# A change to a kernel

A Trainium2 kernel in Tile for eight cores. Each change is traced through the code before it is run; then its result is given, and at the end why.

## The inputs

From the reference program:

~~~python
D_MODEL = 1024
BATCH = 1
SEQ = 1024
DEPTH = 1
GRID_W = 64
CTX_LEN = 256
DA_HEADS = 4
DA_HEAD_DIM = 64
DA_V_DIM = 2 * DA_HEAD_DIM
DA_WIDTH = DA_HEADS * DA_V_DIM
HG_HEADS = 4
HG_HEAD_DIM = 128
HG_WIDTH = HG_HEADS * HG_HEAD_DIM
MIX_WIDTH = DA_WIDTH + HG_WIDTH
IN_WIDTH = 3 * DA_WIDTH + 5 * HG_WIDTH
SPLITS = (DA_WIDTH, 2 * DA_WIDTH, 3 * DA_WIDTH, 3 * DA_WIDTH + HG_WIDTH,
          3 * DA_WIDTH + 2 * HG_WIDTH, 3 * DA_WIDTH + 3 * HG_WIDTH, 3 * DA_WIDTH + 4 * HG_WIDTH)
CTX_KV_END = 3 * DA_WIDTH + 3 * HG_WIDTH
CTX_SPLITS = (DA_WIDTH, 2 * DA_WIDTH, 2 * DA_WIDTH + HG_WIDTH, 2 * DA_WIDTH + 2 * HG_WIDTH)
CHUNK = 64
Q_BLOCK = 128
N_EXPERTS = 16
CAPACITY_FACTOR = 2
EXPERT_FF = 1024
ROPE_THETA = 10000.0
NORM_EPS = 1e-6
kernel_name = "hybrid_diffattn_hgrn2_ecmoe_dit_layer"
_drawn_inputs = setup_float32
def setup_float32(seed: int = 0) -> dict:
    key = jax.random.key(0)
    ks = jax.random.split(key, 24)
    D = D_MODEL
    def nrm(k, shape, scale):
        return jax.random.normal(k, shape, jnp.float32) * scale
    return {
        "x": nrm(ks[0], (BATCH, SEQ, D), 1.0),
        "c": nrm(ks[1], (BATCH, D), 1.0),
        "ctx": nrm(ks[2], (BATCH, CTX_LEN, D), 1.0),
        "c_ctx": nrm(ks[3], (D,), 1.0),
        "w_ada": nrm(ks[4], (DEPTH, D, 6 * D), 0.5 * D ** -0.5),
        "b_ada": nrm(ks[5], (DEPTH, 6 * D), 0.02),
        "norm_pre_mix": 1.0 + nrm(ks[6], (DEPTH, D), 0.05),
        "norm_post_mix": 1.0 + nrm(ks[7], (DEPTH, D), 0.05),
        "norm_pre_ffn": 1.0 + nrm(ks[8], (DEPTH, D), 0.05),
        "norm_post_ffn": 1.0 + nrm(ks[9], (DEPTH, D), 0.05),
        "w_in": nrm(ks[10], (DEPTH, D, IN_WIDTH), D ** -0.5),
        "da_lambda_q1": nrm(ks[11], (DEPTH, DA_HEAD_DIM), 0.1),
        "da_lambda_k1": nrm(ks[12], (DEPTH, DA_HEAD_DIM), 0.1),
        "da_lambda_q2": nrm(ks[13], (DEPTH, DA_HEAD_DIM), 0.1),
        "da_lambda_k2": nrm(ks[14], (DEPTH, DA_HEAD_DIM), 0.1),
        "da_subln": 1.0 + nrm(ks[15], (DEPTH, DA_V_DIM), 0.05),
        "hg_lower_bound": nrm(ks[16], (DEPTH + 1, 2, HG_WIDTH), 0.5),
        "hg_norm": 1.0 + nrm(ks[17], (DEPTH, HG_HEAD_DIM), 0.05),
        "w_out": nrm(ks[18], (DEPTH, MIX_WIDTH, D), MIX_WIDTH ** -0.5),
        "w_router": nrm(ks[19], (DEPTH, D, N_EXPERTS), D ** -0.5),
        "w_gate": nrm(ks[20], (DEPTH, N_EXPERTS, D, EXPERT_FF), D ** -0.5),
        "w_up": nrm(ks[21], (DEPTH, N_EXPERTS, D, EXPERT_FF), D ** -0.5),
        "w_down": nrm(ks[22], (DEPTH, N_EXPERTS, EXPERT_FF, D), EXPERT_FF ** -0.5),
    }
def setup_float32(seed=0):
    import zlib
    import numpy as np
    out = dict(_drawn_inputs(seed))
    spreads = {}
    factors = {'norm_post_ffn': 3.816,
     'da_lambda_k1': 2.731,
     'da_lambda_q2': 3.598,
     'da_lambda_k2': 4.412,
     'da_subln': 2.896}
    for name, (base, spread) in spreads.items():
        noise = np.random.default_rng([zlib.crc32(name.encode()), seed]).standard_normal(out[name].shape)
        drawn = base * np.exp(spread * noise) if base else spread * noise
        out[name] = jnp.asarray(drawn.astype(out[name].dtype))
    for name, factor in factors.items():
        out[name] = (out[name] * factor).astype(out[name].dtype)
    return out
def setup_inputs():
    return {k: jnp.asarray(v).astype(jnp.bfloat16) for k, v in setup_float32(0).items()}
~~~

## The kernel

This version passes the check below. Parts that the changes do not touch are left out, as marked.

~~~python
import numpy as np
import ml_dtypes
from concourse import mybir
import concourse.bass as bass
from concourse.kernels.custom_comms.mesh import (
    tile_mesh_allgather_device,
    tile_mesh_alltoall_device,
)
dt = mybir.dt
Alu = mybir.AluOpType
AF = mybir.ActivationFunctionType
AX = mybir.AxisListType
F16, F32, BF = dt.float16, dt.float32, dt.bfloat16
RG = [list(range(8))]
# ... lines 15 to 22 left out
def _tables():
# ... lines 24 to 35 left out
    ident = np.eye(128)
# ... lines 37 to 45 left out
    c16 = np.concatenate([ident, perm, tri, iot], 1).astype(np.float16)
    return rope, ropeq, sgn2, mask, c16, ident.astype(np.float32), ident.astype(ml_dtypes.bfloat16)
def kernel(tc, ins, outs):
    nc = tc.nc
    V, A, G, T = nc.vector, nc.scalar, nc.gpsimd, nc.tensor
# ... lines 51 to 56 left out
    sgn_d = nc.inline_tensor(sgn_np, name="sgn_c")
    mask_d = nc.inline_tensor(mask_np, name="mask_c")
    c16_d = nc.inline_tensor(c16_np, name="c16_c")
    id32_d = nc.inline_tensor(id32_np, name="id32_c")
    idb_d = nc.inline_tensor(idb_np, name="idb_c")
    from contextlib import ExitStack
    with ExitStack() as st:
        P = st.enter_context(tc.sbuf_pool(name="persist", bufs=1))
        W = st.enter_context(tc.sbuf_pool(name="wts", bufs=1, side="right"))
        PS = st.enter_context(tc.psum_pool(name="ps", bufs=2))
        def big(name, dtype=F32):
            n = 1536 if dtype == F32 else 3072
            return PS.tile([128, n], dtype, name=name, tag="big")
        def small(name, dtype=F32):
            n = 512 if dtype == F32 else 1024
            return PS.tile([128, n], dtype, name=name, tag="s")
        def after(d, ev):
            tc.add_manual_dep(
                d.ins, ev.ins.name, mybir.DependencyInfo(mybir.DependencyClass.Sync, mybir.DependencyReason.DATA), reason="order"
            )
        def rsqrt(out, ss, scale, tmp):
            A.activation(tmp, ss, AF.Ln, bias=eps[:, 0:1], scale=scale)
            A.activation(out, tmp, AF.Exp, scale=-0.5)
        c16 = P.tile([128, 512], F16, name="c16")
        id32 = P.tile([128, 128], F32, name="id32")
        idb = P.tile([128, 128], BF, name="idb")
        sgn = P.tile([128, 4], F32, name="sgn")
        eps = P.tile([128, 1], F32, name="eps")
        ones16 = P.tile([128, 128], BF, name="ones16")
        rows = P.tile([84, 128], BF, name="rows")
        cols = P.tile([128, 84], F32, name="cols")
        ident, perm, tri, iot = (c16[:, i * 128 : (i + 1) * 128] for i in range(4))
        A.preload_act_table_set("natural_log_exp_and_others")
        V.memset(eps[:], EPS)
        V.memset(ones16[:], 1.0)
        phA = ExitStack()
        phI = ExitStack()
        A0 = phI.enter_context(tc.sbuf_pool(name="pI", bufs=1, side="right"))
        phX = ExitStack()
        X0 = phX.enter_context(tc.sbuf_pool(name="pX", bufs=1))
        cin = X0.tile([128, 2], BF, name="cin")
        nc.scalar.dma_start(out=cin[:, 0:1], in_=ins["c"][0, bass.ds(pid * 128, 128)].unsqueeze(1))
        nc.scalar.dma_start(out=cin[:, 1:2], in_=ins["c_ctx"][bass.ds(pid * 128, 128)].unsqueeze(1))
        xown = P.tile([128, 1024], BF, name="xown")
# ... lines 101 to 113 stand in the diff
            out=rows[82:84, :],
            in_=ins["hg_lower_bound"].rearrange("l d x -> l (d x)")[:, bass.ds(dr * 512 + hd * 128, 128)],
        )
        nc.gpsimd.dma_start(out=sgn[:], in_=sgn_d.rearrange("d p f -> p d f")[:, bass.ds(dr, 1), :].rearrange("p d f -> p (d f)"))
        junk = P.tile([128, 1024], BF, name="junk")
        wv = ins["w_in"][0].rearrange("(k p) x -> p k x", p=128)
        win = {}
        late = []
        def winload(n, off):
            win[n] = A0.tile([128, 8, 128], BF, name="w_" + n)
# ... lines 124 to 129 stand in the diff
        nc.sync.dma_start(out=id32[:], in_=id32_d[:, :])
        wr = P.tile([128, 8, 16], BF, name="wr")
        nc.sync.dma_start(out=wr[:], in_=ins["w_router"][0].rearrange("(k p) x -> p k x", p=128))
        def sigmoid_chain(dst, src, scale=-1.0):
            A.activation(dst, src, AF.Exp, scale=scale)
            V.tensor_scalar(out=dst, in0=dst, scalar1=1e18, scalar2=None, op0=Alu.min)
            A.activation(dst, dst, AF.Ln, bias=1.0)
            A.activation(dst, dst, AF.Exp, scale=-1.0)
        csg = X0.tile([128, 2], F32, name="csg")
        cs16 = A0.tile([128, 2], F16, name="cs16")
        sigmoid_chain(csg[:], cin[:])
        V.tensor_tensor(out=cs16[:], in0=csg[:], in1=cin[:], op=Alu.mult)
        ssx = P.tile([128, 2], F32, name="ssx")
        rx = P.tile([128, 2], F32, name="rx")
        rt = P.tile([128, 2], F32, name="rt")
        xro = X0.tile([128, 1024], F16, name="xro")
        xco = X0.tile([32, 1024], F16, name="xco")
        V.memset(ssx[:], 1.0)
        A.activation(junk[:], xown[:], AF.Square, accum_out=ssx[:, 0:1])
        j2 = X0.tile([32, 1024], BF, name="junk2")
        V.tensor_tensor_reduce(
            out=j2[:], in0=xcown[:], in1=xcown[:], scale=1.0, scalar=0.0, op0=Alu.mult, op1=Alu.add, accum_out=ssx[0:32, 1:2],
        )
# ... lines 153 to 161 stand in the diff
                k = h * 4 + k4
# ... lines 163 to 195 stand in the diff
            V.tensor_tensor(out=gs1[:, c], in0=gs1[:, c], in1=cols[:, 0:8], op=Alu.mult)
# ... lines 197 to 219 stand in the diff
        late.append(nc.sync.dma_start(out=wvi[:, :, 0:128], in_=wv[:, :, bass.ds(hd * 128 + 1024, 128)]))
        late.append(nc.sync.dma_start(out=wvi[:, :, 128:256], in_=wv[:, :, bass.ds(hd * 128 + 2560, 128)]))
        rope = A0.tile([128, 2, 1024], F16, name="rope")
        late.append(nc.sync.dma_start(out=rope[:], in_=rope_d[:, :, :]))
        ropeq = A0.tile([128, 2, 512], F16, name="ropeq")
        late.append(nc.sync.dma_start(out=ropeq[:], in_=ropeq_d.rearrange("d p c t -> p d c t")[:, bass.ds(dr, 1)].rearrange("p d c t -> p (d c) t")))
        late.append(winload("hq", hd * 128 + 3072))
        wa2 = W.tile([128, 8192], BF, name="wa2", tag="w_gate0")
        late.append(nc.sync.dma_start(out=wa2[:, 0:4096], in_=ins["w_ada"][0, bass.ds(pid * 128, 128), 2048:6144]))
        wg_in = A0.tile([128, 8, 512], BF, name="wg_in")
        late.append(nc.sync.dma_start(out=wg_in[:], in_=wv[:, :, 3584:4096]))
        def wload(pool, n, e_, tag=None):
            w_ = pool.tile([128, 8, 1024], BF, name=f"{n}{e_}", tag=tag or f"{n}{e_}")
            src = ins["w_out"][0] if n == "w_out" else ins[n][0, e_]
            src = src.rearrange("(k p) f -> p k f", p=128)
            for q_ in range(2):
                i_ = nc.sync.dma_start(out=w_[:, 4 * q_ : 4 * q_ + 4], in_=src[:, 4 * q_ : 4 * q_ + 4])
                late.append(i_)
            return w_
        wo = wload(W, "w_out", 0)
        for i_ in late:
            after(i_, ev)
        phX.close()
        SEG = ((0, 512), (512, 512), (1024, 256))
        H0 = phA.enter_context(tc.sbuf_pool(name="pH", bufs=1, reuse_waits="tile"))
        def mm(ps, w, lo, n, ks=range(8)):
            for k in ks:
                for o in range(0, n, 512):
                    w_ = min(512, n - o)
                    T.matmul(ps[:, o : o + w_], lhsT=w[:, k, :], rhs=hT[:, k, lo + o : lo + o + w_], start=(k == 0), stop=(k == 7))
        msk = H0.tile([128, 512], dt.uint16, name="msk")
        nc.gpsimd.dma_start(out=msk[:], in_=mask_d.rearrange("d p f -> p d f")[:, bass.ds(dr, 1), :].rearrange("p d f -> p (d f)"))
        zps, kps = big("zps"), big("kps")
        for ks in (range(4), range(4, 8)):
            mm(zps, win["f"], 0, 1280, ks)
            mm(kps, win["k"], 0, 1280, ks)
        lbc = P.tile([128, 3], F32, name="lbc")
        V.tensor_tensor(out=lbc[:, 0:1], in0=cols[:, 83:84], in1=cols[:, 82:83], op=Alu.subtract)
        A.activation(lbc[:, 0:1], lbc[:, 0:1], AF.Exp)
        V.tensor_scalar(out=lbc[:, 0:1], in0=lbc[:, 0:1], scalar1=1e18, scalar2=1.0, op0=Alu.min, op1=Alu.add)
        V.reciprocal(out=lbc[:, 0:1], in_=lbc[:, 0:1])
        V.tensor_scalar(out=lbc[:, 1:2], in0=lbc[:, 0:1], scalar1=-1.0, scalar2=1.0, op0=Alu.mult, op1=Alu.add)
        V.tensor_scalar(out=lbc[:, 2:3], in0=lbc[:, 0:1], scalar1=1.0, scalar2=-1.0, op0=Alu.mult, op1=Alu.add)
        e = H0.tile([128, 1284], F32, name="e", tag="f32", bufs=3)[:, 0:1280]
# ... lines 264 to 266 left out
        A.activation(kraw[:], kps[:, 256:1280], AF.Copy)
        V.tensor_copy(out=kT[:, 0:256], in_=kps[:, 0:256])
        lf = H0.tile([128, 1284], F32, name="lf", tag="f32", bufs=3)[:, 0:1280]
        A.activation(lf[:], e[:], AF.Ln, bias=lbc[:, 0:1], scale=lbc[:, 1:2])
        kk = H0.tile([128, 1280], F16, name="kk")
# ... lines 272 to 274 left out
        V.tensor_scalar(out=lfs[:, 2:1282], in0=lf[:], scalar1=-5.4, scalar2=sgn[:, 0:1], op0=Alu.max, op1=Alu.mult)
# ... lines 276 to 278 left out
        V.tensor_tensor_scan(out=E[:], data0=lfs[:, bass.ds(1 - dr, 1282)], data1=zero[:, 0:1].to_broadcast([128, 1282]), initial=0.0, op0=Alu.add, op1=Alu.add)
        G.tensor_scalar(out=kk[:], in0=e[:], scalar1=lbc[:, 2:3], scalar2=lbc[:, 1:2], op0=Alu.mult, op1=Alu.add)
        qps = small("qps")
        hTq = hT[:, :, 256:1280].rearrange("p k (j t) -> p k j t", t=128)
# ... lines 283 to 285 left out
        A.activation(qraw[:], qps[:, 0:512], AF.Copy)
        def rope_apply(dst, raw, cs, sn):
            pr = small("pr")
# ... lines 289 to 292 left out
            G.tensor_tensor(out=t2[:], in0=raw, in1=cs, op=Alu.mult)
            V.tensor_tensor(out=dst, in0=t1[:], in1=t2[:], op=Alu.add)
# ... lines 295 to 299 left out
        for g5 in range(2):
            pv = big("pv")
            for i in range(5):
                for k in range(8):
                    tt = g5 * 5 + i
                    T.matmul(pv[:, i * 256 : i * 256 + 256], lhsT=hT[:, k, tt * 128 : tt * 128 + 128], rhs=wvi[:, k, :], start=(k == 0), stop=(k == 7))
            A.activation(vi[:, g5 * 5 : g5 * 5 + 5, :].rearrange("p a b -> p (a b)"), pv[:, 0:1280], AF.Copy)
        hqps = big("hqps")
        mm(hqps, win["hq"], 256, 1024)
        hq = H0.tile([128, 1024], F16, name="hq")
        A.activation(hq[:], hqps[:, 0:1024], AF.Copy)
        pm2 = small("pm2")
        for ch in range(16, 48):
            T.matmul(pm2[:, ch - 16 : ch - 15], lhsT=wa2[:, (ch - 16) * 128 : (ch - 15) * 128], rhs=cs16[:, 0:1], start=True, stop=True)
        modB = A0.tile([128, 32], F32, name="modB")
        modBall = A0.tile([128, 8, 32], F32, name="modBall")
        V.tensor_copy(out=modB[:], in_=pm2[:, 0:32])
        tile_mesh_allgather_device(tc, modBall[:], modB[:], "R p f -> S p R f", replica_groups=RG)
        mB = P.tile([128, 32], F32, name="mB")
        V.tensor_reduce(out=mB[:], in_=modBall[:].rearrange("p r x -> p x r"), axis=AX.X, op=Alu.add)
        V.tensor_tensor(out=mB[:], in0=mB[:], in1=cols[:, 48:80], op=Alu.add)
        wt = {("w_gate", 0): wload(W, "w_gate", 0)}
        sg = P.tile([128, 512], F16, name="sg")
        pg = small("pg")
        for h in range(4):
            for k in range(8):
                T.matmul(pg[:, h * 128 : h * 128 + 128], lhsT=wg_in[:, k, h * 128 : h * 128 + 128], rhs=hTo[:, k, :], start=(k == 0), stop=(k == 7))
        sgt = H0.tile([128, 512], F32, name="sgt")
        sigmoid_chain(sgt[:], pg[:])
        V.scalar_tensor_tensor(out=sg[:], in0=sgt[:], scalar=cols[:, 81:82], in1=pg[:], op0=Alu.mult, op1=Alu.mult)
        lam = P.tile([128, 4], F32, name="lam")
        lt = P.tile([128, 2, 64], F32, name="lt")
        V.tensor_tensor(out=lt[:], in0=lamr[:, 0:4:2, :], in1=lamr[:, 1:4:2, :], op=Alu.mult)
        V.tensor_reduce(out=lam[:, 0:2], in_=lt[:], axis=AX.X, op=Alu.add)
        A.activation(lam[:, 0:2], lam[:, 0:2], AF.Exp)
        V.tensor_tensor(out=lam[:, 2:3], in0=lam[:, 1:2], in1=lam[:, 0:1], op=Alu.subtract)
        V.tensor_scalar(out=lam[:, 2:3], in0=lam[:, 2:3], scalar1=-0.2, scalar2=None, op0=Alu.add)
        sub8 = P.tile([128, 1], F32, name="sub8")
        V.tensor_scalar(out=sub8[:], in0=cols[:, 80:81], scalar1=0.8, scalar2=None, op0=Alu.mult)
        phI.close()
        W2 = st.enter_context(tc.sbuf_pool(name="wts2", bufs=1, side="right", reuse_waits="tile"))
        wt[("w_up", 0)] = wload(W2, "w_up", 0)
        wt[("w_down", 0)] = wload(W2, "w_down", 0)
        sda = P.tile([128, 8, 64], F16, name="sda")
        rda = P.tile([128, 8, 64], F16, name="rda")
        def attend(i):
            dg = []
            Ps = []
            for sub in range(2):
                sps = big("sps")
                r0 = 64 * sub
                for lo, n in SEG:
                    T.matmul(sps[:, lo : lo + n], lhsT=qT[r0 : r0 + 64, i * 128 : i * 128 + 128], rhs=kT[r0 : r0 + 64, lo : lo + n], start=True, stop=True)
                mx = H0.tile([128, 1], F32, name="mx", tag="mx", bufs=3)
                V.tensor_reduce(out=mx[:], in_=sps[:, 0:1280], axis=AX.X, op=Alu.max)
                nm = H0.tile([128, 1], F32, name="nm", tag="nm", bufs=3)
                V.tensor_scalar(out=nm[:], in0=mx[:], scalar1=-0.125, scalar2=None, op0=Alu.mult)
                p16 = H0.tile([128, 1280], F16, name="p16", tag="p16", bufs=4)
                sm = H0.tile([128, 1], F32, name="sm", tag="sm", bufs=4)
                A.activation(p16[:], sps[:, 0:1280], AF.Exp, bias=nm[:, 0:1], scale=0.125, accum_out=sm[:])
                V.reciprocal(out=sm[:], in_=sm[:])
                if sub == 1:
                    V.tensor_tensor(out=sm[:], in0=sm[:], in1=lam[:, 2:3], op=Alu.mult)
                d_ = H0.tile([128, 128], F16, name="dg", tag="dg", bufs=4)
                V.tensor_scalar(out=d_[:], in0=ident, scalar1=sm[:, 0:1], scalar2=None, op0=Alu.mult)
                dg.append(d_)
                Ps.append(p16)
            aT = H0.tile([128, 1280], F16, name="aT", tag="aT", bufs=2)
            for lo, n in SEG:
                aps = small("aps")
                for o in range(0, n, 128):
                    for sub in range(2):
                        T.matmul(aps[:, o : o + 128], lhsT=Ps[sub][:, lo + o : lo + o + 128], rhs=dg[sub][:], start=(sub == 0), stop=(sub == 1))
                if lo == 512:
                    V.tensor_copy(out=aT[:, lo : lo + n], in_=aps[:, 0:n])
                else:
                    A.activation(aT[:, lo : lo + n], aps[:, 0:n], AF.Copy)
# ... lines 377 to 383 stand in the diff
            A.activation(osq_[:], oda[:], AF.Square)
            pn = small("pn")
            T.matmul(pn[:], lhsT=ones16[:], rhs=osq_[:], start=True, stop=True)
            rn = H0.tile([128, 512], F32, name="rn")
            rsqrt(rn[:], pn[:], 1.0 / 128, rn[:])
            V.scalar_tensor_tensor(out=sda[:].rearrange("p a b -> p (a b)"), in0=oda[:], scalar=sub8[:, 0:1], in1=rn[:], op0=Alu.mult, op1=Alu.mult)
            tile_mesh_alltoall_device(tc, rda[:], sda[:], replica_groups=RG)
        r3 = lambda a: a.rearrange("p (n c) -> p n c", c=32)
        El = r3(E[:, 257:1281])
        prv = H0.tile([128, 32], F32, name="prv")
        end = H0.tile([128, 32], F32, name="end")
        ectx = H0.tile([128, 1], F32, name="ectx")
        gch = H0.tile([128, 32], F32, name="gch")
        kw = H0.tile([128, 1280], F16, name="kw")
        V.tensor_copy(out=prv[:], in_=E[:, bass.ds(dr * 33 + 256, 993)][:, 0:993:32])
        V.tensor_copy(out=end[:], in_=E[:, bass.ds(288 - dr * 31, 993)][:, 0:993:32])
        V.tensor_copy(out=ectx[:], in_=E[:, bass.ds(256 - dr * 255, 1)])
        x32 = H0.tile([128, 1284], F32, name="x32", tag="f32", bufs=3)[:, 0:1024]
        xw = H0.tile([128, 1280], F16, name="xw", tag="xw", bufs=2)
        A.activation(xw[:, 0:256], E[:, 1:257], AF.Exp, bias=ectx[:, 0:1], scale=-1.0)
        V.tensor_tensor(out=r3(x32[:]), in0=end[:].unsqueeze(2).to_broadcast([128, 32, 32]), in1=El, op=Alu.subtract)
        A.activation(xw[:, 256:1280], x32[:], AF.Exp)
        V.tensor_tensor(out=kw[:], in0=kk[:], in1=xw[:], op=Alu.mult)
        V.tensor_tensor(out=gch[:], in0=end[:], in1=prv[:], op=Alu.subtract)
        A.activation(gch[:], gch[:], AF.Exp)
        gct = H0.tile([128, 32], F32, name="gct")
        V.tensor_scalar(out=gct[:], in0=gch[:, ::-1], scalar1=sgn[:, 1:2], scalar2=None, op0=Alu.mult)
        V.scalar_tensor_tensor(out=gct[:], in0=gch[:], scalar=sgn[:, 2:3], in1=gct[:], op0=Alu.mult, op1=Alu.add)
        kTok = H0.tile([128, 10, 128], F16, name="kTok")
        for g in range(2):
            pk = small("pk", F16)
            for i in range(5):
                T.transpose(pk[:, i * 128 : i * 128 + 128], kw[:, (g * 5 + i) * 128 : (g * 5 + i) * 128 + 128], ident)
            V.tensor_copy(out=kTok[:, g * 5 : g * 5 + 5, :].rearrange("p a b -> p (a b)"), in_=pk[:, 0:640])
        Sall = H0.tile([128, 32, 128], F16, name="Sall")
        ps0 = small("ps0")
        for i in range(2):
            T.matmul(ps0[:, 0:128], lhsT=kTok[:, i, :], rhs=vi[:, i, 128:256], start=(i == 0), stop=(i == 1))
        V.tensor_copy(out=Sall[:, bass.ds(31 * dr, 1), :].rearrange("p a b -> p (a b)"), in_=ps0[:, 0:128])
        pdS = H0.tile([128, 8, 4, 128], F16, name="pdS")
        for g in range(2):
            for j in range(4):
                pd = small("pd")
                for i in range(4):
                    r0, tt = 32 * j, 2 + g * 4 + i
                    T.matmul(pd[:, i * 128 : i * 128 + 128], lhsT=kTok[r0 : r0 + 32, tt, :], rhs=vi[r0 : r0 + 32, tt, 128:256], start=True, stop=True, tile_position=(r0, 0))
                A.activation(pdS[:, g * 4 : g * 4 + 4, j, :], pd[:].rearrange("p (a b) -> p a b", b=128), AF.Copy)
        pdf = pdS[:].rearrange("p a b c -> p (a b) c")
        nslot = [m + dr * (31 - 2 * m) for m in range(32)]
        at = lambda t_, m: t_[:, bass.ds(nslot[m], 1), :].rearrange("p a b -> p (a b)")
        for m in range(31):
            V.scalar_tensor_tensor(out=at(Sall, m + 1), in0=at(Sall, m), scalar=gct[:, m : m + 1], in1=at(pdf, m), op0=Alu.mult, op1=Alu.add)
        qx = H0.tile([128, 1024], F16, name="qx", tag="kq")
        x32b = H0.tile([128, 1284], F32, name="x32", tag="f32", bufs=3)[:, 0:1024]
# ... lines 438 to 462 stand in the diff
        vr32 = H0.tile([32, 128], F32, name="vr32")
        vr16 = H0.tile([32, 128], F16, name="vr16")
        V.tensor_copy(out=vr32[:], in_=pvr[0:32, 0:128])
        V.tensor_copy(out=vr16[:], in_=pvr[0:32, 0:128])
        DP = st.enter_context(tc.tile_pool(name="rows_d", bufs=1, space=bass.MemoryType.DRAM))
        d32 = DP.tile([8, 128], F32, name="d32")
        d16 = DP.tile([32, 128], F16, name="d16")
        nc.gpsimd.dma_start(out=d32[:, :], in_=vr32[0:8, :])
        nc.gpsimd.dma_start(out=d16[:, :], in_=vr16[:, :])
        for i in range(4):
# ... lines 473 to 483 stand in the diff
            T.transpose(pxo[:, k * 128 : k * 128 + 128], xown[:, k * 128 : k * 128 + 128], idb[:])
        A.activation(xoT, pxo[:], AF.Copy)
        plg = small("plg")
# ... lines 487 to 497 stand in the diff
        scT = H0.tile([128, 1024], F16, name="scT")
        G.memset(scT[:], 0.0)
        for g in range(2):
            pq = small("pq")
            for i in range(4):
                b = (g * 4 + i) * 128
                T.matmul(pq[:, i * 128 : i * 128 + 128], lhsT=en[:, b : b + 128], rhs=ep[:, b : b + 128], start=True, stop=True)
            V.copy_predicated(out=scT[:, g * 512 : g * 512 + 512], mask=msk[:], data=pq[:])
        attend(2)
        attend(3)
        attend_end()
        shg = P.tile([128, 8, 128], F16, name="shg")
        rhg = P.tile([128, 8, 128], F16, name="rhg")
        for g in range(2):
            pO = small("pO")
            for i in range(4):
                blk = g * 4 + i
                T.matmul(pO[:, i * 128 : i * 128 + 128], lhsT=vi[:, 2 + blk, 128:256], rhs=scT[:, blk * 128 : blk * 128 + 128], start=True, stop=False)
                for j in range(4):
# ... lines 517 to 523 stand in the diff
        inp = lambda k: rda[:, 2 * k : 2 * k + 2, :].rearrange("p a b -> p (a b)") if k < 4 else yin[:, (k - 4) * 128 : (k - 3) * 128]
        osum = Q0.tile([128, 512], F32, name="osum")
        yin = Q0.tile([128, 512], F16, name="yin")
        osq = Q0.tile([128, 512], BF, name="osq")
        rr = Q0.tile([128, 512], F32, name="rr", tag="t4", bufs=3)
        yps = big("yps")
# ... lines 530 to 540 stand in the diff
            T.matmul(yT[:, g * 512 : g * 512 + 512], lhsT=ident, rhs=zer[:], start=True, stop=False)
        oproj(range(4))
        ev = V.tensor_tensor(
            out=osum[:].rearrange("p (a b) -> p a b", a=4), in0=rhg[:, 0:8:2, :], in1=rhg[:, 1:8:2, :], op=Alu.add
        )
        A.activation(osq[:], osum[:], AF.Square)
        V.tensor_tensor(out=osum[:], in0=osum[:], in1=sg[:], op=Alu.mult)
        pss = small("pss")
        T.matmul(pss[:], lhsT=ones16[:], rhs=osq[:], start=True, stop=True)
        rsqrt(rr[:], pss[:], 1.0 / 128, rr[:])
        V.tensor_tensor(out=yin[:], in0=rr[:], in1=osum[:], op=Alu.mult)
        oproj(range(4, 8))
        late = []
        wt[("w_gate", 1)] = wload(Q0, "w_gate", 1)
        for i_ in late:
            after(i_, ev)
        st2 = Q0.tile([128, 8], F32, name="st2")
        yT32 = Q0.tile([128, 1024], F32, name="yT32", tag="t4", bufs=3)
        A.activation(junk[:], yps[:, 0:1024], AF.Square, accum_out=st2[:, 0:1])
        yb = Q0.tile([128, 1024], F32, name="yb", tag="t4", bufs=3)
        V.tensor_tensor(out=yb[:], in0=yps[:, 0:1024], in1=bc[0][:], op=Alu.mult)
        rsqrt(st2[:, 1:2], st2[:, 0:1], 1.0 / 1024, st2[:, 2:3])
        x1 = Q0.tile([128, 1024], F32, name="x1")
        A.activation(yT32[:, 0:512], yT[:, 0:512], AF.Copy)
        A.activation(yT32[:, 512:1024], yT[:, 512:1024], AF.Copy)
        for g in range(2):
            c_ = slice(g * 512, g * 512 + 512)
            V.scalar_tensor_tensor(out=x1[:, c_], in0=yb[:, c_], scalar=st2[:, 1:2], in1=xown[:, c_], op0=Alu.mult, op1=Alu.add)
            A.activation(junk[:, c_], x1[:, c_], AF.Square, accum_out=st2[:, 3 + g : 4 + g])
        V.tensor_tensor(out=st2[:, 3:4], in0=st2[:, 3:4], in1=st2[:, 4:5], op=Alu.add)
        rsqrt(st2[:, 5:6], st2[:, 3:4], 1.0 / 1024, st2[:, 6:7])
        ply = small("ply")
        for k in range(8):
            T.matmul(ply[:, 0:16], lhsT=yT32[:, k * 128 : k * 128 + 128], rhs=wr2[:, k, :], start=(k == 0), stop=(k == 7))
        lg = Q0.tile([128, 16], F32, name="lg")
        V.scalar_tensor_tensor(out=lg[:], in0=ply[:, 0:16], scalar=st2[:, 1:2], in1=lgab[:, 0:16], op0=Alu.mult, op1=Alu.add)
        V.scalar_tensor_tensor(out=lg[:], in0=lg[:], scalar=st2[:, 5:6], in1=lgab[:, 16:32], op0=Alu.mult, op1=Alu.add)
        sm2 = Q0.tile([128, 4], F32, name="sm2")
        V.tensor_reduce(out=sm2[:, 0:1], in_=lg[:], axis=AX.X, op=Alu.max, negate=True)
        aff = Q0.tile([128, 16], F32, name="aff")
        exp_i = A.activation(aff[:], lg[:], AF.Exp, bias=sm2[:, 0:1], accum_out=sm2[:, 1:2])
# ... lines 582 to 595 stand in the diff
        mk = Q0.tile([128, 8, 2], F16, name="mk")
        naf = Q0.tile([128, 8, 2], F32, name="naf")
        V.tensor_scalar(out=naf[:], in0=afm[:], scalar1=-(1.0 + 2.0**-23), scalar2=-1e-37, op0=Alu.mult, op1=Alu.add)
        for e_ in range(2):
            abc = Q0.tile([128, 1024], F32, name="abc", tag="t4", bufs=3)
            for g in range(2):
                pb = small("pbr")
                for k4 in range(4):
                    T.transpose(pb[:, k4 * 128 : k4 * 128 + 128], afm[:, g * 4 + k4, e_ : e_ + 1].to_broadcast([128, 128]), id32[:])
                if g:
                    V.tensor_copy(out=abc[:, g * 512 : g * 512 + 512], in_=pb[:])
                else:
                    A.activation(abc[:, g * 512 : g * 512 + 512], pb[:], AF.Copy)
            Gs = []
            for t_ in range(8):
                G_ = Q0.tile([128, NV * 128], BF, name="G_", tag="G_", bufs=12)
                ev2 = V.tensor_scalar(out=G_[:], in0=abc[:, 0 : NV * 128], scalar1=afm[:, t_, e_ : e_ + 1], scalar2=None, op0=Alu.is_lt)
                Gs.append(G_)
            for t_ in range(NV, 8):
                A.activation(junk[:], abc[:], AF.Sign, bias=naf[:, t_, e_ : e_ + 1], accum_out=rk[:, t_, e_ : e_ + 1])
            prk = small("prk")
            for t_ in range(NV):
                for u_ in range(8):
                    T.matmul(prk[:, t_ : t_ + 1], lhsT=Gs[u_][:, t_ * 128 : t_ * 128 + 128], rhs=ones16[:, 0:1], start=(u_ == 0), stop=(u_ == 7))
            V.tensor_scalar(out=mk[:, 0:NV, e_], in0=prk[:, 0:NV], scalar1=128.0, scalar2=None, op0=Alu.is_lt)
            V.tensor_scalar(out=mk[:, NV:8, e_], in0=rk[:, NV:8, e_], scalar1=-768.0, scalar2=None, op0=Alu.is_lt)
            if e_ == 0:
                late = []
                wt[("w_up", 1)] = wload(Q0, "w_up", 1)
                wt[("w_down", 1)] = wload(W, "w_down", 1, tag="w_out0")
                for i_ in late:
                    after(i_, ev2)
        one16 = Q0.tile([128, 128], F16, name="one16")
        V.memset(one16[:], 1.0)
        pp = small("pp")
        T.matmul(pp[:, 0:16], lhsT=tri, rhs=mk[:].rearrange("p a b -> p (a b)"), start=True, stop=False)
        for t_ in range(7):
            n = 7 - t_
            T.matmul(
                pp[:, 2 * (t_ + 1) : 16], lhsT=one16[:], rhs=mk[:, t_ : t_ + 1, :].to_broadcast([128, n, 2]), start=False, stop=(t_ == 6),
            )
        sl = Q0.tile([128, 8, 2], F32, name="sl")
        V.tensor_tensor(out=sl[:].rearrange("p a b -> p (a b)"), in0=pp[:, 0:16], in1=mk[:].rearrange("p a b -> p (a b)"), op=Alu.mult)
        V.tensor_scalar(out=sl[:], in0=sl[:], scalar1=-1.0, scalar2=None, op0=Alu.add)
# ... lines 640 to 644 left out
        for k2 in range(4):
            pxi = small("pxi")
# ... lines 647 to 652 left out
            else:
                A.activation(xinT[:, k2 * 2 : k2 * 2 + 2].rearrange("p a b -> p (a b)"), pxi[:], AF.Copy)
# ... lines 655 to 672 left out
        def turn(e_):
            ph = small("ph", BF)
# ... lines 675 to 677 left out
        def scat_w(e_):
            pw = small("pw", BF)
            for t_ in range(8):
                T.transpose(pw[:, t_ * 128 : t_ * 128 + 128], oh[:, t_, e_], idb[:])
            A.activation(owT[:, e_], pw[:], AF.Copy)
        def down(py, e_, g):
# ... lines 684 to 689 left out
            else:
                A.activation(o_, py[:, 0:512], AF.Copy, scale=asl[:, 0:1])
        def scatter(g):
            for t_ in range(8):
                pf_ = small("pf_")
# ... lines 695 to 698 left out
                else:
                    A.activation(fs[g][:, t_], pf_[:], AF.Copy)
            tile_mesh_alltoall_device(tc, fr[g][:], fs[g][:], replica_groups=RG, stream=2 + g)
# ... lines 702 to 705 left out
        V.tensor_copy(out=afb[:], in_=afm[:])
        pa = small("pa")
# ... lines 708 to 710 left out
        V.tensor_copy(out=asl[:], in_=pa[:, 0:2])
# ... lines 712 to 714 left out
        with tc.issue_after(silu_i.ins):
            A.preload_act_table_set("natural_log_exp_and_others")
        py = [big("py0"), None]
# ... lines 718 to 720 left out
        py[1] = big("py1")
# ... lines 722 to 731 left out
        V.tensor_tensor(out=st3[:, 2:3], in0=st3[:, 0:1], in1=st3[:, 1:2], op=Alu.add)
        rsqrt(st3[:, 3:4], st3[:, 2:3], 1.0 / 1024, st3[:, 4:5])
        of = Q0.tile([128, 1024], BF, name="of")
        for g in range(2):
            c_ = slice(g * 512, g * 512 + 512)
            fo = Q0.tile([128, 512], F32, name="fo", tag="t4", bufs=3)
            V.scalar_tensor_tensor(out=fo[:], in0=pz[:, c_], scalar=st3[:, 3:4], in1=bc[3][:, c_], op0=Alu.mult, op1=Alu.mult)
            V.tensor_tensor(out=of[:, c_], in0=fo[:], in1=x1[:, c_], op=Alu.add)
            oa = (Q0, W)[g].tile([128, 8, 512], BF, name=f"oa{g}", tag=("h2a", "w_out0")[g])
            tile_mesh_allgather_device(tc, oa[:], of[:, c_], "R p f -> S p R f", replica_groups=RG, stream=4 + g)
            nc.sync.dma_start(out=outs[0][0].rearrange("(r p) f -> p r f", p=128)[:, :, c_], in_=oa[:])
~~~

## The check

Each version is built for the chip and then run in the instruction-level simulator with its race detector on. The run must end, and the outputs must be finite and agree with the reference within bounds. A version can fail by a data race, a semaphore race, a deadlock, NaN or inf, wrong values, a read of memory that it has not written, or a refusal by the build. The simulator fills memory that was never written with NaN and refuses most reads of bytes that still belong to an earlier tile. Tile gives a tile its slot at its first write; tiles of one tag take their slots in the order in which the code first writes them, while other ready work may be reordered; a deadlock over slots is found when the kernel is built.

## Change 1, to the kernel above

~~~diff
--- before.py
+++ after.py
@@ -101,13 +101,10 @@
         nc.sync.dma_start(out=xown[:], in_=ins["x"][0, bass.ds(pid * 128, 128), :])
         xcown = X0.tile([32, 1024], BF, name="xcown")
         nc.sync.dma_start(out=xcown[:], in_=ins["ctx"][0, bass.ds(pid * 32, 32), :])
+        nc.sync.dma_start(out=c16[:], in_=c16_d[:, :])
         wa = X0.tile([128, 2048], BF, name="wa")
         nc.sync.dma_start(out=wa[:], in_=ins["w_ada"][0, bass.ds(pid * 128, 128), 0:2048])
-        nc.sync.dma_start(out=c16[:], in_=c16_d[:, :])
         nc.gpsimd.dma_start(out=idb[:], in_=idb_d[:, :])
-        nc.sync.dma_start(out=rows[32:80, :], in_=ins["b_ada"][0].rearrange("(m x) -> m x", x=128))
-        for i, n in enumerate(("norm_pre_mix", "norm_post_mix", "norm_pre_ffn", "norm_post_ffn")):
-            nc.sync.dma_start(out=rows[8 * i : 8 * i + 8, :], in_=ins[n][0].rearrange("(k c) -> k c", c=128))
         nc.gpsimd.dma_start(out=rows[80:81, :], in_=ins["da_subln"][:, :])
         nc.gpsimd.dma_start(out=rows[81:82, :], in_=ins["hg_norm"][:, :])
         nc.gpsimd.dma_start(
@@ -124,6 +121,9 @@
             return nc.sync.dma_start(out=win[n][:], in_=wv[:, :, bass.ds(off, 128)])
         winload("f", dr * 512 + (hd * 128 + 1536))
         winload("k", hd * 128 + 512)
+        nc.sync.dma_start(out=rows[32:80, :], in_=ins["b_ada"][0].rearrange("(m x) -> m x", x=128))
+        for i, n in enumerate(("norm_pre_mix", "norm_post_mix", "norm_pre_ffn", "norm_post_ffn")):
+            nc.sync.dma_start(out=rows[8 * i : 8 * i + 8, :], in_=ins[n][0].rearrange("(k c) -> k c", c=128))
         lamr = A0.tile([128, 4, 64], BF, name="lamr")
         for i, n in enumerate(("da_lambda_q1", "da_lambda_k1", "da_lambda_q2", "da_lambda_k2")):
             nc.sync.dma_start(out=lamr[:, i, :], in_=ins[n][0:1, :].to_broadcast([128, 64]))
@@ -153,9 +153,10 @@
         rsqrt(rx[:], ssx[:], 1.0 / 1024, rt[:])
         V.tensor_scalar(out=xro[:], in0=xown[:], scalar1=rx[:, 0:1], scalar2=None, op0=Alu.mult)
         V.tensor_scalar(out=xco[:], in0=xcown[:], scalar1=rx[0:32, 1:2], scalar2=None, op0=Alu.mult)
-        mine = [X0.tile([128, 4, 160], F16, name=f"mine{h}") for h in range(2)]
-        recv = [X0.tile([128, 8, 4, 160], F16, name=f"recv{h}") for h in range(2)]
-        pts = []
+        mine = [X0.tile([128, 640 + 64 * (1 - h)], F16, name=f"mine{h}") for h in range(2)]
+        recv = [X0.tile([128, 8, 640 + 64 * (1 - h)], F16, name=f"recv{h}") for h in range(2)]
+        def ag_x(h, stream):
+            tile_mesh_allgather_device(tc, recv[h][:], mine[h][:], "R p f -> S p R f", replica_groups=RG, stream=stream)
         for h in range(2):
             pt = small("pt", F16)
             for k4 in range(4):
@@ -163,33 +164,25 @@
                 T.transpose(pt[:, k4 * 160 : k4 * 160 + 128], xro[:, k * 128 : k * 128 + 128], ident)
                 T.transpose(pt[:, k4 * 160 + 128 : k4 * 160 + 160], xco[:, k * 128 : k * 128 + 128], ident[0:32, 0:32])
             if h == 0:
-                V.tensor_copy(out=mine[h][:].rearrange("p a b -> p (a b)"), in_=pt[:, 0:640])
+                V.tensor_copy(out=mine[h][:, 0:640], in_=pt[:, 0:640])
+                pm = small("pm")
+                for ch in range(16):
+                    T.matmul(pm[:, 2 * ch : 2 * ch + 2], lhsT=wa[:, ch * 128 : ch * 128 + 128], rhs=cs16[:], start=True, stop=True)
+                V.tensor_copy(out=mine[0][:, 640:704].bitcast(F32), in_=pm[:, 0:32])
+                ag_x(0, 1)
             else:
-                A.activation(mine[h][:].rearrange("p a b -> p (a b)"), pt[:, 0:640], AF.Copy)
+                A.activation(mine[h][:], pt[:, 0:640], AF.Copy)
+                ag_x(1, None)
         pc = small("pc", BF)
         T.transpose(pc[:, 0:84], rows[:, :], idb[0:84, 0:84])
         V.tensor_copy(out=cols[:], in_=pc[:, 0:84])
-        modA = X0.tile([128, 32], F32, name="modA")
-        modAall = X0.tile([128, 8, 32], F32, name="modAall")
-        pm = small("pm")
-        for ch in range(16):
-            T.matmul(pm[:, 2 * ch : 2 * ch + 2], lhsT=wa[:, ch * 128 : ch * 128 + 128], rhs=cs16[:], start=True, stop=True)
-        V.tensor_copy(out=modA[:], in_=pm[:, 0:32])
-        def ag_x(h, stream):
-            tile_mesh_allgather_device(
-                tc, recv[h][:].rearrange("p r a b -> p r (a b)"), mine[h][:].rearrange("p a b -> p (a b)"), "R p f -> S p R f",
-                replica_groups=RG, stream=stream,
-            )
-        ag_x(0, 1)
-        tile_mesh_allgather_device(tc, modAall[:], modA[:], "R p f -> S p R f", replica_groups=RG)
-        ag_x(1, None)
         warm = big("warm")
         for i in range(14):
-            T.matmul(warm[:, 0:512], lhsT=ident, rhs=mine[1][:].rearrange("p a b -> p (a b)")[:, 0:512], start=True, stop=True)
+            T.matmul(warm[:, 0:512], lhsT=ident, rhs=mine[1][:, 0:512], start=True, stop=True)
         mA = P.tile([128, 16, 2], F32, name="mA")
         gs1 = P.tile([128, 2, 8], F32, name="gs1")
         sh1 = P.tile([128, 2, 8], F32, name="sh1")
-        V.tensor_reduce(out=mA[:].rearrange("p a b -> p (a b)"), in_=modAall[:].rearrange("p r x -> p x r"), axis=AX.X, op=Alu.add)
+        V.tensor_reduce(out=mA[:].rearrange("p a b -> p (a b)"), in_=recv[0][:, :, 640:704].bitcast(F32).rearrange("p r x -> p x r"), axis=AX.X, op=Alu.add)
         for c in range(2):
             V.tensor_tensor(out=sh1[:, c], in0=mA[:, 0:8, c], in1=cols[:, 32:40], op=Alu.add)
             V.scalar_tensor_tensor(out=gs1[:, c], in0=mA[:, 8:16, c], scalar=1.0, in1=cols[:, 40:48], op0=Alu.add, op1=Alu.add)
@@ -197,23 +190,23 @@
         hT = A0.tile([128, 8, 1280], F16, name="hT")
         ev = None
         for k in range(8):
-            src = recv[k // 4][:, :, k % 4, :]
+            src = recv[k // 4][:, :, (k % 4) * 160 : (k % 4) * 160 + 160]
             dst = hT[:, k, 256:1280].rearrange("p (r t) -> p r t", t=128)
-            if k % 2 == 0:
+            G.tensor_scalar(
+                out=hT[:, k, 0:256].rearrange("p (r t) -> p r t", t=32), in0=src[:, :, 128:160], scalar1=gs1[:, 1, k : k + 1],
+                scalar2=sh1[:, 1, k : k + 1], op0=Alu.mult, op1=Alu.add,
+            )
+            if k % 4 != 1:
                 i_ = V.tensor_scalar(
                     out=dst, in0=src[:, :, 0:128], scalar1=gs1[:, 0, k : k + 1], scalar2=sh1[:, 0, k : k + 1], op0=Alu.mult, op1=Alu.add,
                 )
                 ev = ev or i_
             else:
                 A.activation(dst, src[:, :, 0:128], AF.Identity, bias=sh1[:, 0, k : k + 1], scale=gs1[:, 0, k : k + 1])
-            V.tensor_scalar(
-                out=hT[:, k, 0:256].rearrange("p (r t) -> p r t", t=32), in0=src[:, :, 128:160], scalar1=gs1[:, 1, k : k + 1],
-                scalar2=sh1[:, 1, k : k + 1], op0=Alu.mult, op1=Alu.add,
-            )
         hTo = A0.tile([128, 8, 128], F16, name="hTo")
         for k in range(8):
             G.tensor_scalar(
-                out=hTo[:, k], in0=mine[k // 4][:, k % 4, 0:128], scalar1=gs1[:, 0, k : k + 1], scalar2=sh1[:, 0, k : k + 1], op0=Alu.mult, op1=Alu.add,
+                out=hTo[:, k], in0=mine[k // 4][:, (k % 4) * 160 : (k % 4) * 160 + 128], scalar1=gs1[:, 0, k : k + 1], scalar2=sh1[:, 0, k : k + 1], op0=Alu.mult, op1=Alu.add,
             )
         late.append(winload("q", hd * 128))
         wvi = A0.tile([128, 8, 256], BF, name="wvi")
@@ -377,7 +370,7 @@
             po = small("po")
             for kt in range(10):
                 T.matmul(po[:, 0:128], lhsT=vi[:, kt, 0:128], rhs=aT[:, kt * 128 : kt * 128 + 128], start=(kt == 0), stop=(kt == 9))
-            V.tensor_copy(out=oda[:, i * 128 : i * 128 + 128], in_=po[:, 0:128])
+            A.activation(oda[:, i * 128 : i * 128 + 128], po[:, 0:128], AF.Copy)
         oda = H0.tile([128, 512], F16, name="oda", tag="qo")
         def attend_end():
             osq_ = H0.tile([128, 512], BF, name="osq_")
@@ -438,25 +431,25 @@
         G.tensor_tensor(out=r3(x32b[:]), in0=El, in1=prv[:].unsqueeze(2).to_broadcast([128, 32, 32]), op=Alu.subtract)
         xq = H0.tile([128, 1280], F16, name="xw", tag="xw", bufs=2)
         A.activation(xq[:, 0:1024], x32b[:], AF.Exp)
-        V.tensor_tensor(out=qx[:], in0=hq[:], in1=xq[:, 0:1024], op=Alu.mult)
+        G.tensor_tensor(out=qx[:], in0=hq[:], in1=xq[:, 0:1024], op=Alu.mult)
         x32c = H0.tile([128, 1284], F32, name="x32", tag="f32", bufs=3)[:, 0:1024]
         G.tensor_tensor(out=r3(x32c[:]), in0=El, in1=El[:, :, 16:17].to_broadcast([128, 32, 32]), op=Alu.subtract)
         ep = H0.tile([128, 1024], BF, name="ep")
         en = H0.tile([128, 1024], BF, name="en")
         ep32 = H0.tile([128, 1284], F32, name="ep32", tag="f32", bufs=3)[:, 0:1024]
         A.activation(ep32[:], x32c[:], AF.Exp)
-        V.tensor_tensor(out=ep[:], in0=hq[:], in1=ep32[:], op=Alu.mult)
+        G.tensor_tensor(out=ep[:], in0=hq[:], in1=ep32[:], op=Alu.mult)
         en32 = H0.tile([128, 1284], F32, name="en32", tag="f32", bufs=3)[:, 0:1024]
         A.activation(en32[:], x32c[:], AF.Exp, scale=-1.0)
-        V.tensor_tensor(out=en[:], in0=kk[:, 256:1280], in1=en32[:], op=Alu.mult)
+        G.tensor_tensor(out=en[:], in0=kk[:, 256:1280], in1=en32[:], op=Alu.mult)
         attend(0)
         attend(1)
         vec = P.tile([128, 4, 8], F32, name="vec")
-        V.tensor_tensor(out=vec[:, 0], in0=mB[:, 0:8], in1=cols[:, 8:16], op=Alu.mult)
-        V.tensor_scalar(out=vec[:, 1], in0=mB[:, 16:24], scalar1=1.0, scalar2=None, op0=Alu.add)
-        V.tensor_tensor(out=vec[:, 1], in0=vec[:, 1], in1=cols[:, 16:24], op=Alu.mult)
-        V.tensor_copy(out=vec[:, 2], in_=mB[:, 8:16])
-        V.tensor_tensor(out=vec[:, 3], in0=mB[:, 24:32], in1=cols[:, 24:32], op=Alu.mult)
+        G.tensor_tensor(out=vec[:, 0], in0=mB[:, 0:8], in1=cols[:, 8:16], op=Alu.mult)
+        G.tensor_scalar(out=vec[:, 1], in0=mB[:, 16:24], scalar1=1.0, scalar2=None, op0=Alu.add)
+        G.tensor_tensor(out=vec[:, 1], in0=vec[:, 1], in1=cols[:, 16:24], op=Alu.mult)
+        G.tensor_copy(out=vec[:, 2], in_=mB[:, 8:16])
+        G.tensor_tensor(out=vec[:, 3], in0=mB[:, 24:32], in1=cols[:, 24:32], op=Alu.mult)
         bc = [P.tile([128, 1024], F32 if i == 0 else F16, name=f"bc{i}") for i in range(4)]
         pvr = small("pvr")
         T.transpose(pvr[0:32, 0:128], vec[:].rearrange("p a b -> p (a b)"), id32[:])
@@ -473,11 +466,11 @@
             src = d32[:, :] if i == 0 else d16[8 * i : 8 * i + 8, :]
             nc.sync.dma_start(out=bc[i][:], in_=src.rearrange("a b -> (a b)").unsqueeze(0).to_broadcast([128, 1024]))
         wr32 = H0.tile([128, 8, 16], F32, name="wr32")
-        V.tensor_copy(out=wr32[:], in_=wr[:])
+        G.tensor_copy(out=wr32[:], in_=wr[:])
         wr1 = H0.tile([128, 8, 16], F32, name="wr1")
-        V.tensor_tensor(out=wr1[:], in0=wr32[:], in1=vec[:, 1].unsqueeze(2).to_broadcast([128, 8, 16]), op=Alu.mult)
+        G.tensor_tensor(out=wr1[:], in0=wr32[:], in1=vec[:, 1].unsqueeze(2).to_broadcast([128, 8, 16]), op=Alu.mult)
         wr2 = P.tile([128, 8, 16], F32, name="wr2")
-        V.tensor_tensor(out=wr2[:], in0=wr1[:], in1=vec[:, 0].unsqueeze(2).to_broadcast([128, 8, 16]), op=Alu.mult)
+        G.tensor_tensor(out=wr2[:], in0=wr1[:], in1=vec[:, 0].unsqueeze(2).to_broadcast([128, 8, 16]), op=Alu.mult)
         xoT = H0.tile([128, 1284], F32, name="xoT", tag="f32", bufs=3)[:, 0:1024]
         pxo = small("pxo", BF)
         for k in range(8):
@@ -487,11 +480,11 @@
         for k in range(8):
             T.matmul(plg[:, 0:16], lhsT=xoT[:, k * 128 : k * 128 + 128], rhs=wr1[:, k, :], start=(k == 0), stop=(k == 7))
         wsh = H0.tile([128, 8, 16], F32, name="wsh")
-        V.tensor_tensor(out=wsh[:], in0=wr32[:], in1=vec[:, 2].unsqueeze(2).to_broadcast([128, 8, 16]), op=Alu.mult)
+        G.tensor_tensor(out=wsh[:], in0=wr32[:], in1=vec[:, 2].unsqueeze(2).to_broadcast([128, 8, 16]), op=Alu.mult)
         wsr = H0.tile([128, 16], F32, name="wsr")
         V.tensor_reduce(out=wsr[:], in_=wsh[:].rearrange("p k x -> p x k"), axis=AX.X, op=Alu.add)
         one32 = H0.tile([128, 128], F32, name="one32")
-        V.memset(one32[:], 1.0)
+        G.memset(one32[:], 1.0)
         T.matmul(plg[:, 16:32], lhsT=one32[:], rhs=wsr[:], start=True, stop=True)
         lgab = P.tile([128, 32], F32, name="lgab")
         V.tensor_copy(out=lgab[:], in_=plg[:, 0:32])
@@ -517,7 +510,7 @@
                     c_ = i * 128 + j * 32
                     T.matmul(pO[:, c_ : c_ + 32], lhsT=Sall[:, blk * 4 + j, :], rhs=qx[:, blk * 128 + j * 32 : blk * 128 + j * 32 + 32], start=False, stop=(j == 3))
             (V.tensor_copy if g else (lambda out, in_: A.activation(out, in_, AF.Copy)))(out=shg[:, g * 4 : g * 4 + 4].rearrange("p a b -> p (a b)"), in_=pO[:])
-        tile_mesh_alltoall_device(tc, rhg[:], shg[:], replica_groups=RG)
+        tile_mesh_alltoall_device(tc, rhg[:], shg[:], replica_groups=RG, stream=1)
         phA.close()
         Q0 = st.enter_context(tc.sbuf_pool(name="pB", bufs=1, reuse_waits="tile"))
         wts = lambda e_: [wt[(n, e_)] for n in ("w_gate", "w_up", "w_down")]
@@ -530,11 +523,11 @@
         yT = big("yT")
         def oproj(ks):
             for k in ks:
+                for g in range(2):
+                    T.matmul(yps[:, g * 512 : g * 512 + 512], lhsT=inp(k), rhs=wo[:, k, g * 512 : g * 512 + 512], start=(k == 0), stop=(k == 7))
+            for k in ks:
                 for d in range(8):
                     T.matmul(yT[:, d * 128 : d * 128 + 128], lhsT=wo[:, k, d * 128 : d * 128 + 128], rhs=inp(k), start=False, stop=(k == 7 and d % 4 == 3))
-            for k in ks:
-                for g in range(2):
-                    T.matmul(yps[:, g * 512 : g * 512 + 512], lhsT=inp(k), rhs=wo[:, k, g * 512 : g * 512 + 512], start=(k == 0), stop=(k == 7))
         zer = Q0.tile([128, 512], F16, name="zer")
         V.memset(zer[:], 0.0)
         for g in range(2):
@@ -582,14 +575,15 @@
         with tc.issue_after(exp_i.ins):
             A.preload_act_table_set("silu_and_others")
         V.reciprocal(out=sm2[:, 2:3], in_=sm2[:, 1:2])
-        V.tensor_scalar(out=aff[:], in0=aff[:], scalar1=sm2[:, 2:3], scalar2=None, op0=Alu.mult)
+        aff_i = V.tensor_scalar(out=aff[:], in0=aff[:], scalar1=sm2[:, 2:3], scalar2=None, op0=Alu.mult)
         afm = Q0.tile([128, 8, 2], F32, name="afm")
         h2f = Q0.tile([128, 1024], F16, name="h2f", tag="t4", bufs=3)
         h2 = Q0.tile([128, 1024], BF, name="h2")
-        V.scalar_tensor_tensor(out=h2f[:], in0=x1[:], scalar=st2[:, 5:6], in1=bc[1][:], op0=Alu.mult, op1=Alu.mult)
-        V.tensor_tensor(out=h2[:], in0=h2f[:], in1=bc[2][:], op=Alu.add)
         h2a = Q0.tile([128, 8, 1024], BF, name="h2a")
         tile_mesh_alltoall_device(tc, afm[:], aff[:].rearrange("p (s e) -> p s e", e=2), replica_groups=RG)
+        with tc.issue_after(aff_i.ins):
+            V.scalar_tensor_tensor(out=h2f[:], in0=x1[:], scalar=st2[:, 5:6], in1=bc[1][:], op0=Alu.mult, op1=Alu.mult)
+            V.tensor_tensor(out=h2[:], in0=h2f[:], in1=bc[2][:], op=Alu.add)
         tile_mesh_allgather_device(tc, h2a[:], h2[:], "R p f -> S p R f", replica_groups=RG, stream=1)
         NV = 5
         rk = Q0.tile([128, 8, 2], F32, name="rk")
~~~

### Trace

1. The hunks in order.
 - Load order: `c16` now comes before `wa`; the `rows` loads (0:32, 32:80) move after `winload("k", ...)`.
 - Gather: `mine`/`recv` become flat, with 704 columns for h=0 and 640 for h=1. `modA`, `modAall` and one collective go; `pm` moves between `pt0` and `pt1` on tag `s`.
 - hT: context parts go to G, k=1 and k=5 to A; `hTo` is re-indexed.
 - `oda` copy from V to A.
 - `qx`, `ep`, `en`, `vec`, `wr32`, `wr1`, `wr2`, `wsh` and `one32` move from V to G.
 - `rhg` alltoall takes stream 1.
 - `oproj`: the two loops swap.
 - `h2f`/`h2` move below the `afm` alltoall, under `issue_after(aff_i.ins)`.

2. Loads. Are all of `rows` written before `T.transpose(pc[:, 0:84], rows[:, :], ...)`? The writers are 8*i..8*i+8 for i=0..3 (0:32), 32:80, 80, 81 and 82:84. All still precede the transpose in the code, so the read depends on each. `c16` gains only an earlier load.

3. Shapes of the gather. `640 + 64 * (1 - h)` is 704 for h=0 and 640 for h=1. `pt[:, 0:640]` fills `mine[0][:, 0:640]`, and `pm[:, 0:32]` as F32 fills columns 640:704, which are 64 F16 = 128 bytes = 32 F32. The start byte is 1280, a multiple of 4. For `recv[0]` each rank's row is 1408 bytes, so the F32 view starts at r*1408+1280, again aligned. The Trainium skill's SBUF page requires only an address that is a multiple of the element size. The view is [128, 8, 32], rearranged to [128, 32, 8] and reduced over X to 32, which matches `mA` flattened. For h=1 `A.activation(mine[h][:], pt[:, 0:640], ...)` has 640 on both sides.

4. Is every byte of `mine[0]` written before the gather? The two V copies cover 0:640 and 640:704, and `ag_x(0, 1)` follows both. The view and the base tile are the same tile, so the collective depends on both writes. The reduce reads `recv[0]` after the collective's write.

5. Does the F16 transport alter the F32 bits? Source and destination of the allgather are both F16, so no cast is asked for. The low halves can look like F16 NaNs (exponent bits all ones in about one of 32). No compute instruction reads columns 640:704 as F16: the hT loop reads `(k % 4) * 160` up to 640, `hTo` the same range, and `warm` reads `mine[1]`. A plain copy keeps the bits. Whether a finiteness check looks at a DMA by its declared dtype is not printed; this remains a small risk.

6. PSUM tag `s`, bufs 2: order is `pt0`, `pm`, `pt1`, `pc`. `pt1` takes `pt0`'s slot after the V copy; `pc` takes `pm`'s slot after its copy. `pm` needs `wa` and `cs16`, neither of which waits on `pt1`. There is no cycle. Each `pm` matmul is start and stop over its own two columns, so cleared bits in the bank harm nothing.

7. Space in `pX`: `mine` goes from 2560 to 2688 bytes, and `recv` from 20480 to 11264+10240 = 21504. `modA` (128) and `modAall` (1024) are gone. The net change is 128+1024-128-1024 = 0.

8. hT loop. k=0: `src = recv[0][:, :, 0:160]`, G writes 0:256, V writes 256:1280 and sets `ev`. k=1: A writes 256:1280. k=3: columns 480:640 on V. k=5: `recv[1]` columns 160:320 on A. k=7: columns 480:640 on V. All eight rows are filled in both ranges, and `ev` is still a V instruction from k=0. The G operands `src`, `gs1`, `sh1` and `hT` are all SBUF.

9. Does any moved G op touch PSUM, which GpSimd cannot access? `hq` is an SBUF copy of `hqps`; `xq`, `ep32`, `en32`, `kk`, `mB`, `cols`, `wr`, `vec` and `wr32` are SBUF tiles. `wsr` stays on V. None names a PSUM tile. The `oda` copy reads `po` on ScalarE, which may read PSUM.

10. Do those moves hang on slots of tag `f32` (3)? After `x32`, the order is `x32b`, `x32c`, `ep32`, `en32`, `xoT`. `ep32` needs `x32` released, after the exp into `xw`; `en32` needs `x32b` released, after the exp into `xq`; `xoT` needs `x32c` released, after both exps. G's chain `x32b`, `qx`, `x32c`, `ep`, `en` has no op that needs a later one. Every dependency between G and A or T is still an access to a tile, so Tile places a semaphore, also between two Q7 instructions.

11. `oproj`. Does the swap disturb the seed of `yT`? The seeding `T.matmul(yT[...], lhsT=ident, rhs=zer[:], start=True, stop=False)` for g=0,1 still precedes `oproj(range(4))`, so the first-write order is `yT`, then `yps`, as before. `yps` starts at k=0 in its own banks, 512 F32 columns per g. The `yT` adds for d=0..3 and d=4..7 follow with start=False. In the second call k=4..7 reads `yin`, written just before, and the last stop falls at k=7, d=3 and d=7. The sums are unchanged.

12. Streams. `rhg` moves off the default stream, so it can fly beside the `rda` alltoall; their buffers are disjoint. Could the stream-1 allgather of `h2` mix with it? On one core `h2` depends on `rhg` through `yin`, `yps` and `x1`. A fast core may start it while a peer still awaits `rhg`. The same succession on one stream existed with `rhg` and then `afm` on the default stream. The handshake is in the unseen library, so no fault can be shown here.

13. `h2f` and `h2`. `aff_i` is a V instruction, and its `.ins` is used the same way as that of `exp_i`. Both placed ops run on V and neither feeds `aff_i`, so the added edge closes no cycle. Tag `t4` order stays `rr`, `yb`, `yT32`, `h2f`, `abc`, since the alltoall uses `aff` and `afm` only. `h2` is written before its allgather in the code.

14. Weighing: no printed line yields a race, a cycle, an unwritten read or a wrong index. The riskiest new access is the F32 payload inside the F16 gather. It is closed by the aligned `recv[0][:, :, 640:704].bitcast(F32)` and the equal dtypes on both sides, leaving a small doubt over a finiteness check on the transfer and over stream 1's reuse. The forecast is a pass.

Verdict before the run: it passes the check (chance of passing: 77 in 100).

### Result

The version produced NaN or inf.

~~~text
concourse.bass_interp.WorkerFailure: Worker process crashed during simulation: 1 (exit code 1), 3 (exit code 1), 4 (exit code 1), 5 (exit code 1), 6 (exit code 1), 7 (exit code 1), 8 (exit code 1)
Worker 1 raised bass_rust.NonfiniteError: mine0_180 has 115 nan elements, 0.12761896306818182%
(The other workers' errors are in this exception's `raised`, and on stderr.)
~~~

## Trying a fix

Step 5 left this open. The message's 115 elements at 0.12761896306818182% make 90112 = 128 * 704, all of `mine[0]`. Its 4096 low halves of `pm` sums predict about 128. The transfer must be declared in a dtype under which every word is finite: F32.

~~~diff
--- before.py
+++ after.py
@@ -154,8 +154,10 @@
         V.tensor_scalar(out=xro[:], in0=xown[:], scalar1=rx[:, 0:1], scalar2=None, op0=Alu.mult)
         V.tensor_scalar(out=xco[:], in0=xcown[:], scalar1=rx[0:32, 1:2], scalar2=None, op0=Alu.mult)
-        mine = [X0.tile([128, 640 + 64 * (1 - h)], F16, name=f"mine{h}") for h in range(2)]
-        recv = [X0.tile([128, 8, 640 + 64 * (1 - h)], F16, name=f"recv{h}") for h in range(2)]
+        mine32 = [X0.tile([128, 320 + 32 * (1 - h)], F32, name=f"mine{h}") for h in range(2)]
+        recv32 = [X0.tile([128, 8, 320 + 32 * (1 - h)], F32, name=f"recv{h}") for h in range(2)]
+        mine = [m_[:].bitcast(F16) for m_ in mine32]
+        recv = [m_[:].bitcast(F16) for m_ in recv32]
         def ag_x(h, stream):
-            tile_mesh_allgather_device(tc, recv[h][:], mine[h][:], "R p f -> S p R f", replica_groups=RG, stream=stream)
+            tile_mesh_allgather_device(tc, recv32[h][:], mine32[h][:], "R p f -> S p R f", replica_groups=RG, stream=stream)
         for h in range(2):
             pt = small("pt", F16)
@@ -169,5 +171,5 @@
                 for ch in range(16):
                     T.matmul(pm[:, 2 * ch : 2 * ch + 2], lhsT=wa[:, ch * 128 : ch * 128 + 128], rhs=cs16[:], start=True, stop=True)
-                V.tensor_copy(out=mine[0][:, 640:704].bitcast(F32), in_=pm[:, 0:32])
+                V.tensor_copy(out=mine32[0][:, 320:352], in_=pm[:, 0:32])
                 ag_x(0, 1)
             else:
@@ -183,5 +185,5 @@
         gs1 = P.tile([128, 2, 8], F32, name="gs1")
         sh1 = P.tile([128, 2, 8], F32, name="sh1")
-        V.tensor_reduce(out=mA[:].rearrange("p a b -> p (a b)"), in_=recv[0][:, :, 640:704].bitcast(F32).rearrange("p r x -> p x r"), axis=AX.X, op=Alu.add)
+        V.tensor_reduce(out=mA[:].rearrange("p a b -> p (a b)"), in_=recv32[0][:, :, 320:352].rearrange("p r x -> p x r"), axis=AX.X, op=Alu.add)
         for c in range(2):
             V.tensor_tensor(out=sh1[:, c], in0=mA[:, 0:8, c], in1=cols[:, 32:40], op=Alu.add)
~~~

The payload now travels as the finite F32 values it holds. A packed F16 pair read as F32 takes its exponent from the upper half's five exponent bits and three mantissa bits, so it is all ones only if that F16 is not finite. Bytes and offsets are unchanged: 352 * 4 = 704 * 2. The new risk is the F32-to-F16 view, since only the widening direction was printed; a later fault, such as stream 1's reuse, may also have been hidden. Chance of passing: 80 in 100.

The patched version passed the check.

The pass confirms that the F32 declaration ends the refusal and that the F32-to-F16 view builds. It only quiets the check: each gather carries the same bytes as before. It gives up no part of the change and no overlap. Declaring the h=1 pair F32 as well was not needed, since that tile holds only F16 numbers. The run shows no fault over stream 1's reuse, and the patched version was not run on a chip.

## Why change 1 failed

The deciding rule, borne out by the message and the pass, is that data are tested for finiteness in the dtype through which they are seen, whatever bits were meant. Before the change `modA` and `modAall` were F32 tiles with a gather of their own, and `mine` held F16 numbers alone.

On a chip only the checker objects: no printed compute instruction reads `640:704` as F16, and the Trainium skill's DMA page makes a cast a matter of differing dtypes, which these are not.

The trace in hindsight. Step 5 found the cause and then set it aside: it calls the consequence "a small risk", and step 14 forecasts a pass. Step 14 also counts "the equal dtypes on both sides" as closing the risk, yet F16 on both sides is what presents the F32 words to the check as F16. It named the deciding question, whether a finiteness check goes by the declared dtype, noted that no printed line answers it, and still put the risk down as small.

The multiplication was available: one in 32 over 128 partitions × 32 words makes a NaN pattern on a core near certain, not rare. The check lists "NaN or inf" among the failures, and `mine[h][:]` hands the gather an F16 tile, the only dtype that this transfer is given. Asking which compute instructions read the columns answered the chip's question, not the check's.

Step 1 is also loose: "k=1 and k=5 to A" were there already; k=3 and k=7 moved to V. Step 7's byte sums hold. Step 12's stream doubt was not a fault shown: the patched version keeps the `rhg` and `h2` collectives on stream 1 and passes.

To carry over. When F32 values are packed through a bitcast into a tile declared F16, work out how many half-words form F16 NaN patterns and which whole-tile reads or transfers present them as F16 to a finiteness check; making those reads through an F32 view, by a bitcast or by declaring the tile F32 and reading it without one, satisfies that check where both the F32 values and the F16 part are finite.
